# A change to a kernel

A Trainium2 kernel in raw Bass. Each change is traced through the code before it is run; then its result is given, and at the end why.

## The inputs

From the reference program:

~~~python
D_MODEL = 1024
BATCH = 1
SEQ = 256
DEPTH = 1
A_HEADS = 8
A_HEAD_DIM = 64
A_WIDTH = A_HEADS * A_HEAD_DIM
MOBA_BLOCK = 256
MOBA_TOPK = 3
MOBA_QCHUNK = 32
ROPE_THETA = 10000.0
B_HEADS = 4
B_HEAD_DIM = 128
B_WIDTH = B_HEADS * B_HEAD_DIM
MLSTM_CHUNK = 64
CONV_WIDTH = 4
D_FF = ((8 * D_MODEL + 3 * 256 - 1) // (3 * 256)) * 256
NORM_EPS = 1e-6
IN_SIZES = [A_WIDTH, A_WIDTH, A_WIDTH,
            2 * B_WIDTH,
            B_WIDTH, B_WIDTH,
            B_HEADS, B_HEADS,
            D_MODEL, D_MODEL]
IN_WIDTH = sum(IN_SIZES)
IN_SPLITS = [int(s) for s in np.cumsum(IN_SIZES)[:-1]]
DEPTH_2 = 2
CHUNK = 64
HEAD_DIM = 64
N_SELF_HEADS = 12
N_DIFF_HEADS = 6
N_MEM_HEADS = 4
N_MEM = 256
SELF_WIDTH = N_SELF_HEADS * HEAD_DIM
MEM_WIDTH = N_MEM_HEADS * HEAD_DIM
IN_WIDTH_2 = 3 * SELF_WIDTH + MEM_WIDTH
LEFT_CHUNKS = 8
BAND = (LEFT_CHUNKS + 1) * CHUNK
REL_CLIP = 128
N_REL = 2 * REL_CLIP + 1
Q_BLOCK = 128
D_FF_2 = 2816
EPS = 1e-6
NEG_INF = -1e30
N_MIXERS = 2
def setup_inputs(seed=0):
    out = dict(first_inputs(seed))
    for name, value in second_inputs(seed + 1).items():
        if name != "x":
            out[name + "_2"] = value
    return out
def setup_inputs(seed=0):
    import zlib
    import numpy as np
    out = dict(_drawn_inputs(seed))
    spreads = {}
    factors = {'norm_mix_g': 3.149,
     'b_igate': 64.0,
     'mlstm_norm_g': 6.111,
     'norm_ffn_g': 3.304,
     'ffn1_norm_2': 4.41,
     'mix_norm_2': 3.773,
     'mem_norm_2': 8.0,
     'mem_q_norm_2': 8.0,
     'mem_k_norm_2': 8.0,
     'a_q_norm_2': 8.0,
     'a_k_norm_2': 8.0,
     'a_rel_bias_2': 4.225,
     'b_q_norm_2': 8.0,
     'b_k_norm_2': 7.133,
     'b_lambda_k1_2': 5.093,
     'b_lambda_k2_2': 5.672,
     'b_subln_2': 51.632,
     'ffn2_norm_2': 5.145}
    for name, (base, spread) in spreads.items():
        noise = np.random.default_rng([zlib.crc32(name.encode()), seed]).standard_normal(out[name].shape)
        drawn = base * np.exp(spread * noise) if base else spread * noise
        out[name] = __import__('jax').numpy.asarray(drawn.astype(out[name].dtype))
    for name, factor in factors.items():
        out[name] = (out[name] * factor).astype(out[name].dtype)
    return out
~~~

## The kernel

This version passes the check below. Parts that the changes do not touch are left out, as marked.

~~~python
import math
from contextlib import ExitStack
import numpy as np
import concourse.bass as bass
from concourse import mybir
F32 = mybir.dt.float32
F32R = mybir.dt.float32r
I32 = mybir.dt.int32
ACT = mybir.ActivationFunctionType
ALU = mybir.AluOpType
AX_X = mybir.AxisListType.X
P = 128
SEQ = 256
DM = 1024
RT = SEQ // P
# ... lines 16 to 18 left out
AH, AD = 8, 64
# ... lines 20 to 24 left out
SW, MW = SH * HD, MH * HD
# ... lines 26 to 36 left out
MEMU = [96, 178]
# ... lines 38 to 46 left out
TURN_BANKS = {T_MIX: (4, 5, 6, 7), T_Y0: (4, 5, 2, 3), T_M0: (0, 1, 5, 7), T_M1: (0, 1, 5, 7)}
R_WO0, R_FF0, R_F1, R_WO1, R_F2, R_F3, R_WO2, R_F4 = range(8)
FFN_ROWS = [R_FF0, R_F1, R_F2, R_F3, R_F4]
def place(n, r):
    return 2 * n + r
FRS_READY = [1, 3, 4, 5, 6]
ITEMS = [("A", rt, a, -1) for rt in range(RT) for a in range(AH // 2)]
ITEMS += [("M", rt, a, -1) for rt in range(RT) for a in range(BH // 2)]
for _layer, _kinds in enumerate(("RXRR", "DXDD")):
    ITEMS += [(_kind, rt, a, _layer) for _kind in _kinds for rt in range(RT) for a in range(2)]
IT0 = [12, 28]
SOFT = np.cumsum([k != "M" for k, *_ in ITEMS]).tolist()
DIRECT = [layer == 0 for *_, layer in ITEMS]
NORMED = np.cumsum(DIRECT).tolist()
DIFF = np.cumsum([k == "D" for k, *_ in ITEMS]).tolist()
STREAM0 = 18
SLOTS = 60
Z_ORDER = (0, 3, 6, 9, 1, 4, 2, 5, 7, 8)
# ... lines 65 to 74 stand in the diff
Y_TURNS = {40: 0, 43: 1, 54: 2, 57: 3}
Y_OUT = {V_AT[0][4 * g + 3] + 1: g for g in range(4)}
Y_BANKS = (7, 0, 2, 0)
E0 = (2, 12)
SUB = {0: 0, 2: 1, 3: 2}
def tile_free(n):
    return ("cin", n - 5) if 6 <= n < 10 else ("stream", n + 1 if n < 6 else n - 3)
def turn_at(T, c):
# ... lines 83 to 88 stand in the diff
C_SEL = 1184
C_W = 1192
def shape_constants():
    c = np.zeros((P, C_W), np.float32)
    i = np.arange(P)
    c[:, C_ID:C_ID + P] = np.eye(P)
    c[:, C_MA + P:C_MA + 2 * P] = np.where(i[None, :] > i[:, None], MASKED, 0.0)
    c[:, C_TRI:C_TRI + P] = i[:, None] <= i[None, :]
    c[:, C_ONE:C_ONE + P] = 1.0
    half = AD // 2
    inv = np.float32(10000.0) ** (-np.arange(half, dtype=np.float32) / np.float32(half))
    for rt in range(RT):
        ang = ((rt * P + i).astype(np.float32)[:, None] * inv[None, :]).astype(np.float64)
        c[:, C_COS + rt * AD:C_COS + rt * AD + AD] = np.concatenate([np.cos(ang)] * 2, 1)
        c[:, C_SIN + rt * AD:C_SIN + rt * AD + AD] = np.concatenate([-np.sin(ang), np.sin(ang)], 1)
# ... lines 104 to 108 left out
def build(nc, t, out):
# ... lines 110 to 115 left out
    with ExitStack() as ctx:
# ... lines 117 to 123 left out
        xx = sb("xx", [P, KC, 2, SEQ], F32R)
# ... lines 125 to 129 left out
        memT = sb("memT", [P, KC, SEQ])
        work = sb("work", [P, 10752])
        sc = sb("sc", [P, 2, 512])
        pr = sb("pr", [P, 2, 512])
# ... lines 134 to 160 left out
        sums = sb("sums", [P, 2 * len(ITEMS)])
        nmax = sb("nmax", [P, 2 * len(ITEMS)])
        rec = sb("rec", [P, 48])
        cf = sb("cf", [P, 4])
        with nc.sbuf_tensor("first", [P, 2048], F32) as first, nc.sbuf_tensor("turned_a", [P, 2, 4, SEQ], F32R) as turned_a:
            qT, kT = turned_a[:, 0, :, :], turned_a[:, 1, :, :]
        heads_t = sb("heads_t", [P, 16, SEQ], F32R)
        ps = ctx.enter_context(nc.psum_tensor("ps", [P, 8, 512], F32))
# ... lines 169 to 178 left out
        qkb = region(5120, 2 * BH, SEQ)
        sga = region(7168, RT, DM)
        sgb = region(0, RT, DM, of=first)
        cin = region(0, 2 * BH, SEQ, of=first)
# ... lines 183 to 190 left out
        toep = region(6144, SH, SEQ)
        rt1 = region(6144, 512)
        rt2 = region(6656, 512)
        comb = region(9216, 2, SEQ)
        gain_fin = region(0, DM)
        a_lo = (hhi[:, :, :], hlo[:, :, :])
        def halves(v):
            return v.rearrange("p (a b) -> p a b", b=SEQ)
        def merged_at(b):
            v = slice(2 * b, 2 * b + 2)
            if b < 2:
                return xhi[:, v, :], xlo[:, v, :], 4 + b
            return halves(hhi[:, b - 2, :]), halves(hlo[:, b - 2, :]), b
        y_hi_at = (halves(hhi[:, 0, :]), halves(hhi[:, 1, :]), xhi[:, 4:6, :], xhi[:, 6:8, :])
        y_lo_at = (halves(hlo[:, 0, :]), halves(hlo[:, 1, :]), xlo[:, 4:6, :], xlo[:, 6:8, :])
        qmr = small[:, 136:144]
        def head_chunks(g, which, low):
            c = 8 * (g % 2) + (2 if which == "k" else 0) + (4 if low else 0)
            return heads_t[:, c:c + 2, :]
        rbc0, gate_t = memT[:, 0, :], memT[0:16, 2:4, :].rearrange("p a b -> p (a b)")
        rdg0 = memT[:, 1, :].rearrange("p (r c) -> p r c", r=RT)
        sil = pr[:, 0, :]
        hid = sc[:, 0, :]
        gsc = sc[:, 1, :]
        rsc, frs = small[:, 128:130], small[:, 130:132]
# ... lines 216 to 221 stand in the diff
            return gcol[:, KC * n + c:KC * n + c + 1]
        ident = cst[:, C_ID:C_ID + P]
        const_full, cst_full, wif_full = sem("const_full"), sem("cst_full"), sem("wif_full")
        ident_full, warm_ready = sem("ident_full"), sem("warm_ready")
        half_full = [sem(f"half_full{u}") for u in range(2)]
        half_hi, half_lo = sem("half_hi"), sem("half_lo")
        x_full = [sem(f"x_full{h}") for h in range(2)]
        raw_full = [sem(f"raw_full{s}") for s in range(3)]
        gain_full = sem("gain_full")
        mem_full, toep_full, rel_full, relx_full = sem("mem_full"), sem("toep_full"), sem("rel_full"), sem("relx_full")
        memT_full, mem_hi, mem_lo, tile_ready = sem("memT_full"), sem("mem_hi"), sem("mem_lo"), sem("tile_ready")
        y_tr, y_hi, y_lo, sub_ready = sem("y_tr"), sem("y_hi"), sem("y_lo"), sem("sub_ready")
        out_full = sem("out_full")
        hi_done, lo_done, unit_used = sem("hi_done"), sem("lo_done"), sem("unit_used")
# ... lines 236 to 251 left out
        sc_ready, sc_read, p_ready, comb_ready = sem("sc_ready"), sem("sc_read"), sem("p_ready"), sem("comb_ready")
        pT_ready, pT_evac, pv_ready, o_evac, pn_ready = sem("pT_ready"), sem("pT_evac"), sem("pv_ready"), sem("o_evac"), sem("pn_ready")
# ... lines 254 to 269 left out
        def _(sp):
            def fill(u, slot, src, a):
                if not isinstance(u, int) or u >= 3:
                    sp.wait_ge(lo_done, u - 2)
                sp.dma_start(raw[:, slot, :].rearrange("p (a b) -> p a b", a=a), src)\
                    .then_inc(raw_full[slot], 16)
            def cols(w, k0, nk, c0, n):
                return w.rearrange("(k p) n -> p k n", p=P)[:, k0:k0 + nk, bass.ds(c0, n)]
# ... lines 278 to 349 left out
        def _(pool):
            def load(dst, src):
                pool.dma_start(dst, src).then_inc(const_full, 16)
# ... lines 353 to 368 left out
            def norm(n):
                for c in [place(n, r) for r in range(RT)]:
                    pool.wait_ge(sq_done, 2 * c + 2)
                    pool.tensor_scalar(ms[:, c:c + 1], ss[:, 2 * c:2 * c + 1], ss[:, 2 * c + 1:2 * c + 2], EPS,
                                       ALU.add, ALU.add)\
# ... lines 374 to 377 left out
            def head_norm(e, n, size):
                pool.wait_ge(hss_ready, e + 1)
                pool.tensor_scalar(hms[:, e % 4, 0:n], hss[:, e % 4, 0:n], 1.0 / size, EPS, ALU.mult, ALU.add)\
# ... lines 381 to 384 left out
            def sub_norm(j):
                pool.wait_ge(sub_sq, j + 1)
                pool.tensor_scalar(gms[:, j, :], gss[:, j, :], 1.0 / (2 * HD), EPS, ALU.mult, ALU.add).then_inc(sub_ms, 1)
                pool.wait_ge(sub_ms, j + 1)
                pool.tensor_tensor(grs[:, j, :], gms[:, j, :], mhalf[:, :].to_broadcast([P, 4]), ALU.pow).then_inc(sub_rs, 1)
            def query_norm(e, r):
                pool.wait_ge(hss_ready, e + 1)
                pool.tensor_scalar(hms[:, e % 4, 0:MH], hss[:, e % 4, 0:MH], 1.0 / HD, EPS, ALU.mult, ALU.add)\
# ... lines 393 to 400 left out
            pool.tensor_scalar(ms[:, 0:2], ss[:, 0:2], EPS, None, ALU.add).then_inc(pool_ms, 2)
# ... lines 402 to 406 left out
            with nc.allow_non_contiguous_dma(reason="small"):
# ... lines 408 to 411 left out
                for n, v in enumerate(col):
# ... lines 413 to 415 left out
            for n, v in enumerate(["b_q_norm_2", "b_k_norm_2"]):
                load(headg[:, n, :], across(t[v][0]))
            for n, v in enumerate(["b_lambda_q1_2", "b_lambda_k1_2", "b_lambda_q2_2", "b_lambda_k2_2"]):
# ... lines 419 to 434 left out
            diagonals = bass.AP(tensor=relx.tensor, offset=0, ap=[[1, P], [512, SH], [1, SEQ]])
# ... lines 436 to 463 left out
        def _(act):
# ... lines 465 to 477 left out
            def square(n, src, r, ready=None):
                for h in range(2):
# ... lines 480 to 483 left out
                    act.activation(xn[:, r, v], src[:, r, v], ACT.Square, scale=DM ** -0.5,
                                   accum_out=ss[:, c:c + 1]).then_inc(sq_done, 1)
            def turned(T, parts=range(4)):
                for b in parts:
                    act.wait_ge(tr_ps, 4 * T + b + 1)
                    bank = TURN_BANKS[T][b]
                    act.activation(xhi[:, 2 * b:2 * b + 2, :], halves(ps[:, bank, :]), ACT.Copy)\
                        .then_inc(xhi_done, 2)
            def turned_gain(T, n, half, part=range(4)):
                for c in [4 * half + i for i in part]:
                    bank, a = turn_at(T, c)
# ... lines 495 to 498 left out
                    act.activation(xhi[:, c, :], ps[:, bank, a:a + SEQ], ACT.Copy, scale=gain_col(n, c))\
                        .then_inc(xhi_done, 1)
            def boundary(T, n, idx, u, sums_of):
                square(sums_of, res, 0, (res_done, 4 * idx))
                turned_gain(T, n, 0)
                hi(u + 1, (u + 1) % 3)
                turned_gain(T, n, 1)
                square(sums_of, res, 1, (res_done, 4 * idx + 2))
                hi(u + 2, (u + 2) % 3)
                if sums_of != n:
                    for r in range(RT):
                        square(n, res, r, (xn_ready, 2 * r))
            def head_square(e, src, n, scale=1.0):
                if e >= 2:
                    act.wait_ge(hss_ready, e - 1)
                act.activation(sq[:, e % 2, 0:n], src, ACT.Square, scale=scale).then_inc(hsq_ready, 1)
            def exps(i):
# ... lines 516 to 525 stand in the diff
            def evac_pT(i):
                kind, r, a, L = ITEMS[i]
                n = (1 if kind == "D" else 2) * (2 if kind == "X" else r + 1) * P
                bank = 6 if L < 0 else 0
                act.wait_ge(pT_ready, i + 1)
                if i >= 2:
                    act.wait_ge(pv_ready, i - 1)
                act.activation(pT[:, i % 2, 0:n], ps[:, bank, 0:n], ACT.Copy).then_inc(pT_evac, 1)
            def ffn(f, u0, follow):
                j0 = STEPS * f
                def silu(J):
                    act.wait_ge(g_scaled, J + 1)
                    if not isinstance(J, int) or J > 0:
                        act.wait_ge(h_mul, J)
                    act.activation(sil, gsc, ACT.Silu).then_inc(silu_done, 1)
                def gate_copy(J, u, bank=0):
# ... lines 542 to 544 left out
                    act.activation(halves(gsc), gate_parts(bank)[1], ACT.Copy).then_inc(gate_cross, 1)
                def up_copy(J, u):
# ... lines 547 to 549 left out
                    act.activation(halves(ups), gate_parts(2)[1], ACT.Copy).then_inc(up_cross, 1)
# ... lines 551 to 555 left out
                act.activation(rbc, ps[:, 6, 0:SEQ], ACT.Copy).then_inc(rb_ready, 1)
# ... lines 557 to 583 left out
            act.activation(cf[:, 3:4], mhalf[:, :], ACT.Square)
# ... lines 585 to 605 left out
            for u in range(PROJ):
                if u < PROJ - 1:
                    hi(u + 3, u % 3)
                if u == 1:
                    act.wait_ge(gate_dve, 2)
                    act.activation(small[:, 8:16], small[:, 0:8], ACT.Exp, scale=-1.0).then_inc(act_chain, 1)
# ... lines 612 to 621 left out
                if u == 2:
                    act.wait_ge(rb0_ps, 1)
                    act.activation(rbc0, ps[:, 6, 0:SEQ], ACT.Copy).then_inc(rb0_ready, 1)
# ... lines 625 to 630 left out
                if u == 6:
                    act.wait_ge(gate_dve, 7)
                    for r in range(RT):
                        for h in range(BH):
                            v = lw[:, h, 0:P] if r == 0 else lw[:, h, P:3 * P]
                            act.activation(v, v, ACT.Exp, bias=small[:, 40 + 4 * r + h:41 + 4 * r + h])
                    act.activation(small[:, 56:64], small[:, 48:56], ACT.Exp, scale=-1.0).then_inc(lw_exp, 1)
# ... lines 638 to 643 left out
                if u == 7:
                    act.wait_ge(lam_in, 2)
                    act.activation(lam[:, 2:4], lam[:, 0:2], ACT.Exp).then_inc(lam_out, 1)
# ... lines 647 to 670 left out
            for m in range(2):
                for b in range(2 * m, 2 * m + 2):
                    act.wait_ge(merged_ps, b + 1)
                    dst, _, bank = merged_at(b)
                    act.activation(dst, halves(ps[:, bank, :]), ACT.Copy).then_inc(merged_hi, 1)
# ... lines 676 to 688 left out
            for L in range(2):
                ffn(1 + 2 * L, FFU[1 + 2 * L], 2)
                u, e0, i0, base = MEMU[L], E0[L], IT0[L], STREAM0 + 12 * L
                T, n, idx = T_M0 + 3 * L, N_M0 + 3 * L, R_F1 + 3 * L
                def tile_out(k):
# ... lines 694 to 700 left out
                    row, src = rstd[:, c:c + 1], ps[:, DENSE_BANKS[k], :]
                    if s < 5:
                        v = slice(0, MW) if s == 0 else slice(256, 512) if s == 2 else slice(0, 512)
                        head_square(e0 + k, src[:, v], v.stop - v.start, row)
                    dst = kv[:, r, :] if s == 0 else z2[:, r, 512 * s - 512:512 * s]
                    act.activation(dst, src, ACT.Copy, scale=row).then_inc(stream_evac, 1)
# ... lines 707 to 722 left out
                for h in range(SLOTS):
                    if L == 0 and h in Y_OUT:
                        g = Y_OUT[h]
                        act.wait_ge(pv_ready, i0 + 4 * g + 4)
                        act.activation(y_hi_at[g], halves(ps[:, 1, :]), ACT.Copy).then_inc(y_hi, 1)
                    for i in items_at(S_AT[L], h - 1):
                        exps(i0 + i)
# ... lines 730 to 735 left out
                    for i in items_at(T_AT[L], h):
                        evac_pT(i0 + i)
                    if h < 48 and h % 8 in (5, 7):
                        tile_out(2 * (h // 8) + (h % 8 == 7))
                    if L == 1 and h - 1 in (V_AT[1][3], V_AT[1][11], V_AT[1][15]):
                        g = V_AT[1].index(h - 1) // 4
# ... lines 742 to 751 left out
                    if L == 1 and h in Y_TURNS:
                        g = Y_TURNS[h]
                        act.wait_ge(y_tr, g + 1)
                        act.activation(y_hi_at[g], halves(ps[:, Y_BANKS[g], :]), ACT.Copy,
# ... lines 756 to 763 left out
        def _(dve):
# ... lines 765 to 778 left out
            def scaled(n, src, dst, r):
# ... lines 780 to 783 left out
                for h in range(2):
                    v = slice(512 * h, 512 * h + 512)
                    dve.scalar_tensor_tensor(out=dst[:, r, v], in0=src[:, r, v], scalar=rstd[:, c:c + 1],
                                             in1=gain_fin[:, v], op0=ALU.mult, op1=ALU.mult)\
                        .then_inc(xn_ready, 1)
            def turned(T, parts=range(4)):
                for b in parts:
                    dve.wait_ge(xhi_done, KC * T + 2 * b + 2)
                    v = slice(2 * b, 2 * b + 2)
                    bank = TURN_BANKS[T][b]
                    dve.tensor_tensor(xlo[:, v, :], halves(ps[:, bank, :]), xhi[:, v, :], ALU.subtract)\
                        .then_inc(xlo_done, 2)
            def head_sum(e, n, size):
# ... lines 797 to 799 left out
                src = sq[:, e % 2, 0:n * size]
                dve.tensor_reduce(hss[:, e % 4, 0:n], src.rearrange("p (h d) -> p h d", d=size), AX_X, ALU.add)\
# ... lines 802 to 805 left out
            def turned_gain(T, n, half, part=range(4)):
                for c in [4 * half + i for i in part]:
                    bank, a = turn_at(T, c)
                    dve.wait_ge(xhi_done, KC * T + c + 1)
                    dve.scalar_tensor_tensor(out=xlo[:, c, :], in0=ps[:, bank, a:a + SEQ], scalar=gain_col(n, c),
# ... lines 811 to 826 left out
            def residual(idx, u_last, factor, r, banks=(4, 6), parts=range(2)):
                for h in parts:
# ... lines 829 to 833 left out
                    dve.scalar_tensor_tensor(out=res[:, r, v], in0=ps[:, banks[r] + h, :], scalar=factor,
                                             in1=res[:, r, v], op0=ALU.mult, op1=ALU.add).then_inc(res_done, 1)
            def rotate(v, h, cos, sin, t1, t2):
# ... lines 837 to 843 left out
                                       ALU.mult))
                return dve.tensor_tensor(v, t1[:, 0:n], t2[:, 0:n], ALU.add)
            def rotate_pair(v, r):
                cos = ropes[:, 0, r, :, :].unsqueeze(2).to_broadcast([P, 2, 4, HD])
                dve.tensor_tensor(rt1.rearrange("p (n h d) -> p n h d", n=2, h=4), v.rearrange("p (n h d) -> p n h d", n=2, h=4),
                                  cos, ALU.mult)
                swapped = v.rearrange("p (n h two d) -> p n h two d", n=2, h=4, two=2)[:, :, :, ::-1, :]
                sin = ropes[:, 1, r, :, :].rearrange("p n (two d) -> p n two d", two=2).unsqueeze(2)
                ins = dve.tensor_tensor(rt2.rearrange("p (n h two d) -> p n h two d", n=2, h=4, two=2), swapped,
                                        sin.to_broadcast([P, 2, 4, 2, HD // 2]), ALU.mult)
                link(ins)
                return dve.tensor_tensor(v, rt1, rt2, ALU.add)
            def blocks(v):
                return v.rearrange("p (a b) -> p a b", b=P)
            def scores(i):
# ... lines 859 to 866 stand in the diff
                        dve.wait_ge(lw_exp, 1)
                    for e in range(2):
                        h = 2 * a + e
                        v = lw[:, h, off:off + nk]
                        ins = dve.tensor_tensor_reduce(out=v, in0=ps[:, bank + e, 0:nk], in1=v, scale=BD ** -0.5,
                                                       scalar=0.0, op0=ALU.mult, op1=ALU.add,
# ... lines 873 to 880 stand in the diff
                for e in range(2):
                    if kind == "R":
                        mask = toep[:, 4 * max((i - IT0[L]) // 4 - 1, 0) + 2 * a + e, ::-1][:, SEQ - nk:SEQ]
                    elif kind != "X":
                        c = (C_MA if kind == "A" else C_MB) + SEQ - nk
                        mask = cst[:, c:c + nk]
                    scale = hrs[:, n % 12, 2 * a + e:2 * a + e + 1] if kind == "D" else -1.0
# ... lines 888 to 900 stand in the diff
            def normalise(i):
# ... lines 902 to 908 stand in the diff
            def combine(i):
                kind, r, a, L = ITEMS[i]
                if kind != "D":
                    return
                nk = P * (r + 1)
                c, k = comb[:, i % 2, 0:nk], 2 * (i % 2)
                dve.wait_ge(p_ready, SOFT[i])
                link(dve.reciprocal(cf[:, k:k + 1], sums[:, 2 * i + 1:2 * i + 2]))
# ... lines 917 to 924 stand in the diff
                    dve.wait_ge(gate_cross, J + 1)
                    dve.tensor_tensor(halves(gsc), gate_parts(bank)[0], halves(gsc), ALU.add).then_inc(gate_sum, 1)
                def gate_scaled(J):
                    dve.wait_ge(gate_sum, J + 1)
                    dve.tensor_tensor(halves(gsc), halves(gsc), rbc.unsqueeze(1).to_broadcast([P, 2, SEQ]), ALU.mult)\
                        .then_inc(g_scaled, 1)
                def up_add(J):
                    dve.wait_ge(up_cross, J + 1)
                    dve.tensor_tensor(halves(ups), gate_parts(2)[0], halves(ups), ALU.add).then_inc(up_sum, 1)
                def hidden(J):
                    dve.wait_ge(up_sum, J + 1)
                    dve.wait_ge(silu_done, J + 1)
                    if not isinstance(J, int) or J > 0:
                        dve.wait_ge(h_ready, J)
                    dve.tensor_tensor(hid, sil, ups, ALU.mult).then_inc(h_mul, 1)
# ... lines 940 to 979 left out
            dve.memset(pr[:, 0, 0:P], 0.0).then_inc(warm_ready, 1)
# ... lines 981 to 992 left out
            dve.tensor_tensor_reduce(out=xn[:, 1, :], in0=res[:, 1, :], in1=res[:, 1, :], scale=1.0 / DM, scalar=0.0,
                                     op0=ALU.mult, op1=ALU.add, accum_out=ss[:, 1:2]).then_inc(sq_done, 2)
# ... lines 995 to 1007 left out
            def conv(j):
# ... lines 1009 to 1011 left out
                for d in range(1, CONV):
                    c = 8 * (CONV - 1 - d) + j
                    ins = dve.scalar_tensor_tensor(out=o[:, d:SEQ], in0=x[:, 0:SEQ - d], scalar=cw[:, c:c + 1],
                                                   in1=o[:, d:SEQ], op0=ALU.mult, op1=ALU.add)
# ... lines 1016 to 1018 left out
            for u in range(PROJ):
# ... lines 1020 to 1028 left out
                if u in (5, 6):
                    for b in range(2):
                        n = 2 * (u - 5) + b
                        dve.wait_ge(qk_sb, n + 1)
                        src = (qT, kT)[u - 5][:, 2 * b:2 * b + 2, :].rearrange("p a b -> p (a b)")
                        dve.scalar_tensor_tensor(out=a_lo[u - 5][:, b, :], in0=ps[:, 4 + n, :],
                                                 scalar=SCALE if u == 5 else 1.0, in1=src,
# ... lines 1036 to 1040 left out
                if QKB <= u < VB:
# ... lines 1042 to 1044 left out
                    dve.tensor_tensor(cin[:, 2 * j:2 * j + 2, :], halves(ps[:, (6 + j) % 4, :]),
                                      rbc0.unsqueeze(1).to_broadcast([P, 2, SEQ]), ALU.mult).then_inc(cin_done, 1)
                if u == 0:
# ... lines 1048 to 1050 left out
                    for r in range(RT):
                        ins = dve.scalar_tensor_tensor(out=gates[:, r, :], in0=ps[:, 4, 8 * r:8 * r + 8],
                                                       scalar=rstd[:, r:r + 1], in1=bif[:, :], op0=ALU.mult, op1=ALU.add)
# ... lines 1054 to 1065 left out
                if u == 4:
                    dve.wait_ge(gate_ps, 5)
                    tri = cst[:, C_MA + P:C_MA + 2 * P].unsqueeze(1).to_broadcast([P, 2, P])
                    for b in range(2):
                        a = ps[:, 6 + b, :].rearrange("p (h s) -> p h s", h=2)
                        w = lw[:, 2 * b:2 * b + 2, :]
                        dve.tensor_tensor(w[:, :, 0:P], a[:, :, 0:P], tri, ALU.add)
                        dve.tensor_copy(w[:, :, P:2 * P], a[:, :, 0:P])
                        ins = dve.tensor_tensor(w[:, :, 2 * P:3 * P], a[:, :, P:2 * P], tri, ALU.add)
# ... lines 1075 to 1079 left out
                    dve.tensor_tensor(small[:, 48:56], small[:, 88:96], small[:, 112:120], ALU.add)\
# ... lines 1081 to 1133 left out
                if u == 7:
# ... lines 1135 to 1139 left out
                    for n in range(2):
                        dve.tensor_tensor_reduce(out=lamv[:, 2 * n, :], in0=lamv[:, 2 * n, :], in1=lamv[:, 2 * n + 1, :],
                                                 scale=1.0, scalar=0.0, op0=ALU.mult, op1=ALU.add,
# ... lines 1143 to 1151 left out
                    dve.tensor_scalar(trig[:, 1, :], ang, 1 / TWO_PI, 0.0, ALU.mult, ALU.add)
                    link(dve.tensor_scalar(trig[:, 2, :], ang, 1 / TWO_PI, 0.25, ALU.mult, ALU.add))
                    link(dve.tensor_scalar(trig[:, 1:3, :], trig[:, 1:3, :], ROUND, -ROUND, ALU.add, ALU.add))
                    for n in range(2):
                        src = ang
                        for part in (PI_1, PI_2, PI_3):
                            link(dve.scalar_tensor_tensor(out=trig[:, 3 + n, :], in0=trig[:, 1 + n, :], scalar=-part,
                                                          in1=src, op0=ALU.mult, op1=ALU.add))
                            src = trig[:, 3 + n, :]
                    link(dve.tensor_scalar(trig[:, 4, :], trig[:, 4, :], math.pi / 2, None, ALU.add))
# ... lines 1162 to 1164 left out
                if u == 8:
                    dve.wait_ge(lam_out, 1)
                    link(dve.tensor_tensor(lam[:, 5:6], lam[:, 3:4], lam[:, 2:3], ALU.subtract))
                    dve.tensor_scalar(lam[:, 4:5], lam[:, 5:6], -LAM_INIT, None, ALU.add)
# ... lines 1169 to 1183 left out
            def merge(half, r):
# ... lines 1185 to 1187 left out
                dve.tensor_tensor(sc[:, r, :], ps[:, PROJ_BANKS[2 * half] + r, :], sga[:, r, v], ALU.mult)
                link(dve.tensor_tensor(pr[:, r, :], ps[:, PROJ_BANKS[2 * half + 1] + r, :], sgb[:, r, v], ALU.mult))
                dve.tensor_tensor(sc[:, r, :], sc[:, r, :], pr[:, r, :], ALU.add).then_inc(merged_sum, 1)
            def merged_rest(b):
                dve.wait_ge(merged_hi, b + 1)
                h, l, bank = merged_at(b)
                dve.tensor_tensor(l, halves(ps[:, bank, :]), h, ALU.subtract).then_inc(merged_lo, 1)
# ... lines 1195 to 1212 left out
            for L in range(2):
                ffn(1 + 2 * L, FFU[1 + 2 * L], 2)
                u, e0, i0, base = MEMU[L], E0[L], IT0[L], STREAM0 + 12 * L
# ... lines 1216 to 1222 left out
                def heads_rest(h):
# ... lines 1224 to 1227 left out
                    dve.scalar_tensor_tensor(out=head_chunks(g, which, True), in0=ps[:, 7, :].rearrange("p (a b) -> p a b", b=SEQ),
# ... lines 1229 to 1231 left out
                def y_rest(g):
                    dve.wait_ge(y_hi, 4 * L + g + 1)
                    dve.scalar_tensor_tensor(out=y_lo_at[g], in0=halves(ps[:, Y_BANKS[g] if L else 1, :]),
# ... lines 1235 to 1249 left out
                def group_out(g):
                    i, c = i0 + 4 * g, 16 + 8 * (g % 2)
                    heads, size = (2, 2 * HD) if ITEMS[i][0] == "D" else (4, HD)
# ... lines 1253 to 1255 left out
                    dve.wait_ge(p_ready, SOFT[i + 3])
# ... lines 1257 to 1277 left out
                for h in range(SLOTS):
                    if h in (4, 8):
                        turned_gain(T, n, h // 8)
                    if L == 0 and h == S_AT[0][0]:
                        dve.wait_ge(toep_ready, 1)
                    if L == 1 and h - 2 in S_AT[1][0:4]:
                        combine(i0 + S_AT[1].index(h - 2))
                    if h - 1 in HEAD_TURNS:
                        heads_rest(h - 1)
                    if 0 <= h - 1 < 40 and (h - 1) % 8 in (5, 7):
                        k = 2 * ((h - 1) // 8) + ((h - 1) % 8 == 7)
                        head_sum(e0 + k, MH if k // 2 in (0, 2) else 8, HD)
                    if L == 1:
                        for g in (0, 2, 3):
                            if h == V_AT[1][4 * g + 3] + 3:
                                differential_norm(g)
                    for r, d in enumerate((9, 10)):
                        if h >= d and (h - d) % 8 == 0 and (h - d) // 8 in (0, 1, 3, 4):
                            head_scale(2 * ((h - d) // 8) + r)
                    if L == 1 and h - 1 in Y_TURNS:
# ... lines 1298 to 1307 stand in the diff
                            group_out(i // 4)
                    if L == 1 and h - 1 in S_AT[1][8:]:
                        combine(i0 + S_AT[1].index(h - 1))
                    if L == 1 and (h - 1) // 8 in (1, 3, 4) and (h - 1) % 8 in (5, 7):
                        rotated(2 * ((h - 1) // 8) + ((h - 1) % 8 == 7))
                    if h >= 2 and (h + 6) % 4 < 2:
                        lo_half(u + (h + 6) // 4, (h + 6) % 4)
                boundary(T_F2 + 3 * L, N_F2 + 3 * L, R_WO1 + 3 * L, WO[1 + L] + 3, None, FFU[2 + 2 * L])
                if L == 0:
                    ffn(2, FFU[2], 2)
                    boundary(T_F3, N_F3, R_F2, FFU[2] + 32, 2, FFU[3])
                else:
                    ffn(4, FFU[4], 1)
                    dve.wait_ge(frs_ready, FRS_READY[4])
                    for r in range(RT):
                        residual(R_F4, FFU[4] + 32, frs[:, r:r + 1], r)
        @block.tensor
        def _(pe):
# ... lines 1326 to 1331 left out
            def x(k, a=0, n=SEQ):
                return xhi[:, k, a:a + n], xlo[:, k, a:a + n]
            def turn_part(T, b, src):
                for c in (2 * b, 2 * b + 1):
                    for r in range(RT):
                        a = 256 * (c % 2) + P * r
                        ins = pe.transpose(ps[:, TURN_BANKS[T][b], a:a + P], src[:, r, P * c:P * c + P], ident)
                ins.then_inc(tr_ps, 1)
            def turn_rows(T, r, parts, done):
                pe.wait_ge(res_done, done)
                for b in parts:
                    first = 4 * (b // 2) + b % 2
                    for c in (first, first + 2):
                        bank, a = turn_at(T, c)
                        a += P * r
                        ins = pe.transpose(ps[:, bank, a:a + P], res[:, r, P * c:P * c + P], ident)
                    if r == RT - 1:
                        ins.then_inc(tr_ps, 1)
            def against_both(bank, slot, n, k, start):
                both = xx[:, k, :, :].rearrange("p a b -> p (a b)")
                return pe.matmul(ps[:, bank + n, :], whi[:, slot, 256 * k + P * n:256 * k + P * n + P], both,
                                 start=start, stop=False)
            def against_first(bank, slot, n, k, stop):
                return pe.matmul(ps[:, bank + n, 0:SEQ], wlo[:, slot, 256 * k + P * n:256 * k + P * n + P], xhi[:, k, :],
# ... lines 1356 to 1369 left out
            def column_unit(u, slot, bank):
                pe.wait_ge(hi_done, u + 1)
                for n in range(2):
                    for k in range(KC):
                        against_both(bank, slot, n, k, k == 0)
                pe.wait_ge(lo_done, u + 1)
                for n in range(2):
                    for k in range(KC):
                        ins = against_first(bank, slot, n, k, k == KC - 1)
# ... lines 1379 to 1385 left out
            def narrow(u, slot, bank, T=None):
                pe.wait_ge(lo_done, u + 1)
                for n in range(2):
                    for k in range(KC):
                        if T is not None and n == 0:
                            pe.wait_ge(xlo_done, KC * T + k + 1)
                        ins = three(ps[:, bank, 256 * n:256 * n + 256], w(slot, 256 * k + P * n, P), x(k),
# ... lines 1393 to 1468 left out
                gate_up(j0 + 10, u0 + 29, (u0 + 29) % 3)
                if f in (1, 3):
                    down_step(j0 + 9, u0 + 31, (u0 + 31) % 3, 1)
                    last_one(u0 + 32, (4, 6), hidden(0), (h_ready, j0 + 11))
                else:
                    last_two(u0 + 31, (4, 6), (hidden(1), hidden(0)), [(h_ready, j0 + 10), (h_ready, j0 + 11)],
                             next_T, FFN_ROWS[f])
            def item_scores(i):
                kind, r, a, L = ITEMS[i]
                nk = SEQ if kind == "X" else P * (r + 1)
                if L < 0 and i > 0:
                    pe.wait_ge(sc_read, i)
                if L >= 0:
                    j = i - IT0[L]
# ... lines 1483 to 1494 stand in the diff
                        continue
                    v = slice(HD * e, HD * e + HD)
                    if kind == "A":
                        q, k = qT[v, a, P * r:P * r + P], kT[v, a, 0:nk]
                        ql = a_lo[0][v, a // 2, 256 * (a % 2) + P * r:256 * (a % 2) + P * r + P]
                        kl = a_lo[1][v, a // 2, 256 * (a % 2):256 * (a % 2) + nk]
                    else:
                        q, ql = [head_chunks(g, "q", low)[v, a, P * r:P * r + P] for low in (False, True)]
                        k, kl = [head_chunks(g, "k", low)[v, a, 0:nk] for low in (False, True)]
                    ins = three(o, (q, ql), (k, kl), True, True)
                ins.then_inc(sc_ready, 1)
            def item_turn(i):
                kind, r, a, L = ITEMS[i]
                nb = 2 if kind == "X" else r + 1
                if kind == "M":
                    pe.wait_ge(sc_read, i + 1)
                elif kind == "D":
                    pe.wait_ge(comb_ready, DIFF[i])
                elif DIRECT[i]:
                    pe.wait_ge(pn_ready, NORMED[i])
                else:
                    pe.wait_ge(p_ready, SOFT[i])
                bank = 6 if L < 0 else 0
                if i > 0:
                    pe.wait_ge(pT_evac, i)
                if L == 1 and i - IT0[L] == 8:
                    pe.wait_ge(y_lo, 4 * L + 2)
                for e in range(1 if kind == "D" else 2):
                    for b in range(nb):
                        if kind == "M":
                            src = lw[:, 2 * a + e, P * (r + b):P * (r + b) + P]
# ... lines 1526 to 1532 stand in the diff
            def item_pv(i):
                kind, r, a, L = ITEMS[i]
                nb = 2 if kind == "X" else r + 1
                pe.wait_ge(pT_evac, i + 1)
                if i in (4, 8):
                    pe.wait_ge(o_evac, i // 4)
                if i == 10:
                    pe.wait_ge(mh_ready, 1)
                if L >= 0:
                    g, base = (i - IT0[L]) // 4, STREAM0 + 12 * L
                    if g != 1:
                        pe.wait_ge(stream_evac, base + (5 if g == 0 else 11) + r)
                    if g > 0 and (i - IT0[L]) % 4 == 0:
                        if L == 0:
# ... lines 1547 to 1563 left out
                for e in range(1 if kind == "D" else 2):
                    h = a if kind == "D" else 2 * a + e
                    size = P if kind in "MD" else HD
                    bank, col = (7, size * h) if L < 0 else (1, 256 * r + size * h)
                    for b in range(nb):
# ... lines 1569 to 1575 left out
                        ins = pe.matmul(ps[:, bank, col:col + size], pT[:, i % 2, c:c + P], v,
                                        start=(b == 0), stop=(b == nb - 1))
                ins.then_inc(pv_ready, 1)
            def idle(n):
                for _ in range(n):
                    pe.matmul(ps[:, 0, 0:P], pr[:, 0, 0:P], pr[:, 0, 0:P], start=True, stop=True)
            pe.wait_ge(warm_ready, 1)
            idle(8)
            def turn_x(half):
                pe.wait_ge(x_full[half], 16 * RT)
                for b in (2 * half, 2 * half + 1):
                    for c in (2 * half + b, 2 * half + b + 2):
                        bank, a = turn_at(T_MIX, c)
                        for r in range(RT):
                            ins = pe.transpose(ps[:, bank, a + P * r:a + P * r + P], res[:, r, P * c:P * c + P], ident)
# ... lines 1591 to 1618 left out
            for u in range(PROJ):
# ... lines 1620 to 1642 left out
                if u == 1:
# ... lines 1644 to 1647 left out
                    for r in range(RT):
                        for part in range(2):
                            a = SEQ * part + P * r
# ... lines 1651 to 1704 left out
            def merged_turn(half):
                pe.wait_ge(merged_sum, 2 * half + 2)
                for b in (2 * half, 2 * half + 1):
                    for c in range(2):
                        for r in range(RT):
                            a = 256 * c + P * r
                            cc = 2 * (b % 2) + c
                            ins = pe.transpose(ps[:, merged_at(b)[2], a:a + P], sc[:, r, P * cc:P * cc + P], ident)
# ... lines 1713 to 1746 left out
            for L in range(2):
                ffn(1 + 2 * L, FFU[1 + 2 * L], T_F1 + 3 * L, R_FF0 if L == 0 else R_F2)
                u, base, i0, T, idx = MEMU[L], STREAM0 + 12 * L, IT0[L], T_M0 + 3 * L, R_F1 + 3 * L
# ... lines 1750 to 1786 left out
                def turn_heads(h):
# ... lines 1788 to 1798 left out
                    src = kv[:, :, 0:MW] if c0 is None else z2[:, :, c0:c0 + 256]
                    for c in range(2):
                        for r in range(RT):
                            a = 256 * c + P * r
                            ins = pe.transpose(ps[:, 7, a:a + P], src[:, r, P * c:P * c + P], ident)
                    ins.then_inc(tr_heads, 1)
                def turn_product(g):
# ... lines 1806 to 1811 left out
                    if g == 2:
                        pe.wait_ge(sc_read, i0 + 16)
# ... lines 1814 to 1819 left out
                for h in range(SLOTS):
# ... lines 1821 to 1826 left out
                    for i in items_at(S_AT[L], h):
                        item_scores(i0 + i)
                    for i in items_at(V_AT[L], h):
                        item_pv(i0 + i)
                    for i in items_at(T_AT[L], h):
                        item_turn(i0 + i)
# ... lines 1833 to 1844 left out
def kernel(**inputs):
# ... lines 1846 to 1852 left out
    for L in range(2):
# ... lines 1854 to 1859 left out
    given["mem_t"] = np.asarray(inputs["mem_2"])[0].reshape(SEQ, KC, P).transpose(2, 1, 0)
# ... lines 1861 to 1864 left out
    out = nc.dram_tensor("out", (1, SEQ, DM), F32, kind="ExternalOutput").ap()
# ... lines 1866 to 1868 left out
~~~

## The check

Each version is built for the chip and then run in the instruction-level simulator with its race detector on. The run must end, and the outputs must be finite and agree with the reference within bounds. A version can fail by a data race, a semaphore race, a deadlock, NaN or inf, wrong values, a read of memory that it has not written, or a refusal by the build. The simulator fills memory that was never written with NaN and refuses most reads of bytes that still belong to an earlier tile.

## Change 1, to the kernel above

~~~diff
--- before.py
+++ after.py
@@ -65,10 +65,12 @@
 Z_Q, Z_K, Z_V = (0, 768, 1024, 1536), (256, None, 1280, 1792), (512, None, 2048, 2304)
 OUT_ROWS = (0, 3, 1, 2)
 DENSE_BANKS = (2, 3, 6, 4, 5, 6, 4, 5, 6, 4, 5, 6)
-S_AT = (25, 27, 29, 31, 33, 35, 37, 39, 43, 44, 46, 47, 48, 49, 50, 51)
-S_AT = (S_AT, S_AT)
-T_AT = [tuple(h + (3 if i < (8, 4)[L] else 2) for i, h in enumerate(S_AT[L])) for L in range(2)]
-V_AT = (tuple(h + (2 if i >= 12 else 1) for i, h in enumerate(T_AT[0])), tuple(h + 1 for h in T_AT[1]))
+S_AT = ((25, 25, 30, 30, 35, 35, 40, 40, 43, 43, 46, 46, 48, 48, 51, 51),
+        (25, 27, 29, 31, 33, 35, 37, 39, 43, 44, 46, 47, 48, 49, 50, 51))
+T_AT = ((28, 29, 33, 34, 38, 39, 43, 44, 46, 47, 49, 50, 51, 52, 54, 55),
+        tuple(h + (3 if i < 4 else 2) for i, h in enumerate(S_AT[1])))
+V_AT = ((30, 30, 35, 35, 40, 40, 45, 45, 48, 48, 51, 51, 53, 53, 56, 56), tuple(h + 1 for h in T_AT[1]))
+PAIRED = (True, False)
 HEAD_TURNS = {16: (1, "k"), 21: (0, "k"), 23: (0, "q"), 26: (1, "q"), 36: (2, "k"), 38: (2, "q"), 44: (3, "k"), 46: (3, "q")}
 HEAD_COUNT = {h: n for n, h in enumerate(sorted(HEAD_TURNS))}
 HEADS_THERE = (3, 4, 6, 8)
@@ -83,6 +85,9 @@
     return TURN_BANKS.get(T, range(4))[2 * (c // 4) + c % 2], SEQ * (c % 4 // 2)
 def items_at(slots, h):
     return [i for i, at in enumerate(slots) if at == h]
+def s_place(i):
+    L = ITEMS[i][3]
+    return (SEQ * (i % 2), i - i % 2 + 2) if L >= 0 and PAIRED[L] else (0, i + 1)
 def s_bank(i):
     return 4 if ITEMS[i][3] < 0 else 2
 C_ID, C_MA, C_TRI, C_ONE, C_COS, C_SIN, C_MB, C_INV = 0, 128, 384, 512, 640, 768, 896, 1152
@@ -216,6 +221,8 @@
         rbc = sq[:, 0, 0:SEQ]
         rdg = sq[:, 1, 0:SEQ].rearrange("p (r c) -> p r c", r=RT)
         ups = pr[:, 1, :]
+        def maps(i):
+            return (sc, pr)[i % 4 // 2][:, i % 2, :]
         def gate_parts(bank):
             return ps[:, bank:bank + 2, 0:SEQ], ps[:, bank:bank + 2, SEQ:2 * SEQ]
         def gain_col(n, c):
@@ -516,10 +523,8 @@
                 kind, r, a, L = ITEMS[i]
                 nk = SEQ if kind == "X" else P * (r + 1)
                 act.wait_ge(sc_read, i + 1)
-                if i >= 2:
-                    act.wait_ge(pT_ready, i - 1)
                 for e in range(2):
-                    ins = act.activation(pr[:, i % 2, 256 * e:256 * e + nk], sc[:, i % 2, 256 * e:256 * e + nk], ACT.Exp,
+                    ins = act.activation(maps(i)[:, 256 * e:256 * e + nk], maps(i)[:, 256 * e:256 * e + nk], ACT.Exp,
                                          bias=nmax[:, 2 * i + e:2 * i + e + 1], scale=-1.0,
                                          accum_out=sums[:, 2 * i + e:2 * i + e + 1])
                 ins.then_inc(p_ready, 1)
@@ -859,8 +864,8 @@
                 kind, r, a, L = ITEMS[i]
                 nk = SEQ if kind == "X" else P * (r + 1)
                 bank = s_bank(i)
-                s = ps[:, bank:bank + 2, 0:nk]
-                dve.wait_ge(sc_ready, i + 1)
+                s = ps[:, bank:bank + 2, s_place(i)[0]:s_place(i)[0] + nk]
+                dve.wait_ge(sc_ready, s_place(i)[1])
                 if kind == "M":
                     off = P if r else 0
                     if i == 8:
@@ -873,8 +878,8 @@
                                                        accum_out=small[:, 64 + 4 * r + h:65 + 4 * r + h])
                     ins.then_inc(sc_read, 1)
                     return
-                if i >= 2:
-                    dve.wait_ge(p_ready, SOFT[i - 2])
+                if i >= 4:
+                    dve.wait_ge(pT_ready, i - 3)
                 if kind == "D":
                     n = E0[L] + 2 * {0: 1, 2: 3, 3: 4}[(i - IT0[L]) // 4] + r
                     dve.wait_ge(hrs_ready, n + 1)
@@ -888,13 +893,13 @@
                     if kind == "X":
                         dve.wait_ge(hrs_ready, E0[L] + 4 + r + 1)
                         zero = cst[:, C_MA:C_MA + P].unsqueeze(1).to_broadcast([P, 2, P])
-                        ins = dve.tensor_tensor_reduce(out=blocks(sc[:, i % 2, 256 * e:256 * e + nk]), in0=zero,
+                        ins = dve.tensor_tensor_reduce(out=blocks(maps(i)[:, 256 * e:256 * e + nk]), in0=zero,
                                                        in1=blocks(s[:, e, :]),
                                                        scale=qmr[:, MH * r + 2 * a + e:MH * r + 2 * a + e + 1],
                                                        scalar=3.0e38, op0=ALU.add, op1=ALU.min,
                                                        accum_out=nmax[:, 2 * i + e:2 * i + e + 1])
                         continue
-                    ins = dve.tensor_tensor_reduce(out=sc[:, i % 2, 256 * e:256 * e + nk], in0=s[:, e, :], in1=mask,
+                    ins = dve.tensor_tensor_reduce(out=maps(i)[:, 256 * e:256 * e + nk], in0=s[:, e, :], in1=mask,
                                                    scale=scale, scalar=3.0e38, op0=ALU.add, op1=ALU.min,
                                                    accum_out=nmax[:, 2 * i + e:2 * i + e + 1])
                 ins.then_inc(sc_read, 1)
@@ -902,7 +907,7 @@
                 kind, r, a, L = ITEMS[i]
                 nk = SEQ if kind == "X" else P * (r + 1)
                 total = sums[:, 2 * i:2 * i + 2]
-                v = halves(pr[:, i % 2, :])[:, :, 0:nk]
+                v = halves(maps(i))[:, :, 0:nk]
                 dve.wait_ge(p_ready, SOFT[i])
                 link(dve.reciprocal(total, total))
                 dve.tensor_tensor(v, v, total.unsqueeze(2).to_broadcast([P, 2, nk]), ALU.mult).then_inc(pn_ready, 1)
@@ -917,8 +922,8 @@
                 link(dve.scalar_tensor_tensor(out=cf[:, k + 1:k + 2], in0=sums[:, 2 * i:2 * i + 1], scalar=lam[:, 4:5],
                                               in1=cf[:, k:k + 1], op0=ALU.mult, op1=ALU.mult))
                 dve.wait_ge(pT_ready, i - 1)
-                dve.scalar_tensor_tensor(out=c, in0=pr[:, i % 2, 256:256 + nk], scalar=cf[:, k + 1:k + 2],
-                                         in1=pr[:, i % 2, 0:nk], op0=ALU.mult, op1=ALU.add).then_inc(comb_ready, 1)
+                dve.scalar_tensor_tensor(out=c, in0=maps(i)[:, 256:256 + nk], scalar=cf[:, k + 1:k + 2],
+                                         in1=maps(i)[:, 0:nk], op0=ALU.mult, op1=ALU.add).then_inc(comb_ready, 1)
             def ffn(f, u0, follow):
                 j0 = STEPS * f
                 def gate_add(J, bank=0):
@@ -1298,10 +1303,11 @@
                         y_rest(Y_TURNS[h - 1])
                     if L == 0 and h in Y_OUT:
                         y_rest(Y_OUT[h])
+                    if L == 0:
+                        for i in items_at(T_AT[0], h + 1):
+                            normalise(i0 + i)
                     for i in items_at(S_AT[L], h):
                         scores(i0 + i)
-                    if L == 0 and h - 1 in S_AT[0]:
-                        normalise(i0 + S_AT[0].index(h - 1))
                     if L == 1 and h in V_AT[1]:
                         i = items_at(V_AT[1], h)[-1]
                         if i % 4 == 3:
@@ -1483,12 +1489,12 @@
                     g = j // 4
                     if j % 4 == 0:
                         pe.wait_ge(heads_lo, 8 * L + HEADS_THERE[g])
-                    if j >= 1:
+                    if j >= 1 and not (PAIRED[L] and i % 2):
                         pe.wait_ge(sc_read, i)
                 if i == 8:
                     pe.wait_ge(qkb_ready, 1)
                 for e in range(2):
-                    o = ps[:, s_bank(i) + e, 0:nk]
+                    o = ps[:, s_bank(i) + e, s_place(i)[0]:s_place(i)[0] + nk]
                     if kind == "M":
                         lhs, rhs = qkb[:, 2 * a + e, P * r:P * r + P], qkb[:, BH + 2 * a + e, 0:nk]
                         ins = pe.matmul(o, lhs, rhs, start=True, stop=True)
@@ -1526,7 +1532,7 @@
                         elif kind == "D":
                             src = comb[:, i % 2, P * b:P * b + P]
                         else:
-                            src = pr[:, i % 2, 256 * e + P * b:256 * e + P * b + P]
+                            src = maps(i)[:, 256 * e + P * b:256 * e + P * b + P]
                         c = P * (e * nb + b)
                         ins = pe.transpose(ps[:, bank, c:c + P], src, ident)
                 ins.then_inc(pT_ready, 1)
~~~

### Trace

1. Hunks in order.
   - Schedule: new `S_AT`, `T_AT`, `V_AT` for layer 0, and `PAIRED`. Layer 1 is restated.
   - `s_place(i)`: column offset in banks 2 and 3, and the `sc_ready` value.
   - `maps(i)`: a view of `sc` or `pr`.
   - `exps`: in place on `maps(i)`; the wait on `pT_ready` is removed.
   - `scores`: PSUM slice and `sc_ready` value from `s_place`; the `p_ready` wait becomes `pT_ready, i - 3` for `i >= 4`; output to `maps(i)`.
   - `normalise`, `combine`: operands on `maps(i)`.
   - DVE slot loop: `normalise` moves ahead of `scores`, keyed by `T_AT[0]`.
   - `item_scores`: no `sc_read` wait for odd items of a paired layer; output offset.
   - `item_turn`: source `maps(i)`.

2. Item numbers: A is 0 to 7, M is 8 to 11, layer 0 is 12 to 27, layer 1 is 28 to 43. Layer 1's tables: `T_AT[1]` adds 3 for i < 4 and 2 after, and V is T+1. The old code gave `(8, 4)[1]` = 4 and V = T+1. Layer 1's timing is therefore unchanged.

3. `s_place`. Item 12 gives (0, 14), 13 gives (256, 14), 14 gives (0, 16), 27 gives (256, 28). The largest slice is 256+256 = 512 columns, one bank. Layer 1 and L < 0 give (0, i+1), as before. Since 12 is even, pairs are (12,13), (14,15) and so on, each with one kind and one r.

4. Can PE write bank 2 or 3 while DVE reads it? Item 12 is written, then 13 with no wait. DVE's `scores(12)` waits `sc_ready` >= 14, so both are finished. PE's item 14 waits `sc_read` >= 14, so both reads are finished. The last pair is the same: DVE waits 28, and PE's item 26 waits `sc_read` 26. No overlap, so no bank conflict.

5. Does item 13's `start=True` harm item 12? It clears written-bits of the whole bank on its quadrants, but not data, as the Trainium skill's PSUM page says. Item 12's group in that bank is already complete, since `three(o, ..., True, True)` finishes before item 13 issues. Item 12's columns keep their values and nothing is accumulated into them later. Half e uses partitions `HD*e` and bank 2+e, so two row tiles never meet in one bank. Closed.

6. Could the pair wait deadlock? PE issues 12 and 13 in the same slot; only j % 4 == 0 carries the `heads_lo` wait, and 13's `sc_read` wait is gone. DVE's wait for 14 is therefore reachable.

7. `maps`: i % 4 of 0, 1, 2, 3 gives `sc0`, `sc1`, `pr0`, `pr1`. The reuse distance is 4. DVE waits `pT_ready` >= i-3, meaning item i-4 has been transposed. Unless item i-4 is an M item, which does not use `maps`, that transpose waited `pn_ready`, `p_ready` or `comb_ready`, so exps, normalise or combine of i-4 are complete too. For item 4, `pT_ready` >= 1 covers item 0. The removed wait in `exps` is therefore replaced: ACT's in-place write follows `sc_read` i+1, after DVE has passed this wait.

8. Does the new DVE wait create a cycle in the projection phase, whose slots are left out? Previously `scores(i)` waited for `exps(i-2)`, which waited `pT_ready` i-3. The same dependency already existed transitively, so no new edge appears for items 4 to 7. M items return before the wait. Item 12 waits `pT_ready` 9, which item 8 supplies long before.

9. Other users of `sc` and `pr`. `sil`, `ups`, `hid`, `gsc` are `pr0`, `pr1`, `sc0`, `sc1`. Before item 12 DVE consumed `sil` and `ups` in `hidden` after `silu_done` and `up_sum`. DVE's last read of `hid`, in `split`, precedes the `h_ready` that PE waits for before its item 12 scores, and DVE waits for those. After item 27, ACT's `gate_copy` writes `gsc`, which PE's transpose of item 25 now reads. Its wait lines are left out, but it reads gate products from PSUM, and PE completes matmuls in order after that transpose. In `merge`, `sc` was last read by PE for items 4 and 5, `pr` for 6 and 7; `pr` already had PE as reader, and 4 and 5 are earlier. The `idle` reads of `pr[:, 0, 0:P]` at the start precede the `sc_ready` that item 2's write waits on.

10. Layer 0 dependencies by slot, j = i - 12:
    - j0: scores PE/DVE 25, exps 26, normalise 27 (T = 28), turn 28, evac 28, pv 30.
    - j5: scores 35, exps 36, normalise 38, turn 39, pv 40.
    - j12: scores 48, exps 49, normalise 50, turn 51, pv 53.
    - j15: scores 51, exps 52, normalise 54, turn 55, pv 56.
    
    Each consumer comes no earlier than its producer. For j10 it is 46, 47, 48, 49, 51. `T_AT[0]` rises strictly, so `pn_ready` increments in `NORMED` order.

11. Buffer waits of DVE in those slots: j4 at 35 needs j0 turned (28). j8 at 43 needs j4 (38). j12 at 48 needs j8 (46), and j13 needs j9 (47). j14 at 51 needs j10 (49), j15 needs j11 (50). All are earlier slots. Layer 1: j4 at 33 needs 28, j12 at 48 needs 45.

12. `pT` has two halves; `evac_pT(i)` waits `pv_ready` i-1. j2 at 33 needs pv j0 at 30. j8 at 46 needs j6 at 45. j10 at 49 needs j8 at 48. The tight case is j12: its evac at 51 needs pv j10, also slot 51. PE issues `item_pv` before `item_turn` in a slot, and that pv needs the evac of j10 at 49. No cycle.

13. Bank 1 and `Y_OUT`: V+1 gives 36, 46, 52, 57, all below 60. ACT waits `pv_ready` for the group, and DVE waits `y_hi`. The next groups' first pv are at 40, 48, 53, after `y_rest` at 36, 46, 52. The wait itself is in left-out lines, under the unchanged `g > 0` test. Group 2 writes `xhi[:, 4:6]` at 52, after the streamed tiles, whose last evacuation is slot 47. pv for j8 at 48 needs `stream_evac` base+11 (ACT slot 45); j10 needs base+12 (slot 47).

14. Head chunks: g = 2 overwrites g = 0 from slot 36, whose last scores are at 30. g = 3 overwrites g = 1 from 44, whose last scores are at 40. Group 3 needs eight `heads_lo`; the last comes in DVE slot 47, before scores at 48. Group 2 needs six by 43, and they come by 39. Query scaling for X needs `hrs_ready` 7 at slot 35 and 8 at 40; the sums are at DVE slots 22 and 24.

15. Layer 1 `combine` reads `maps(i)` after `p_ready`; j3's combine is in slot 33, before `scores` of j4 in the same slot. A later writer of those bytes still waits on the transpose, hence on `comb_ready`. `normalise` is linked between reciprocal and multiply, and its in-place operand waits `p_ready` SOFT[i]. PE reads after `pn_ready`. All operands on `maps(i)` are fp32 SBUF slices, legal for ACT, DVE and the transpose.

16. Forecast: no fault found. The riskiest new access is item 13's write beside item 12's unread scores in banks 2 and 3. It closes on `dve.wait_ge(sc_ready, s_place(i)[1])` with value i+2 for even items, and PE's `sc_read` wait at each even item. The remaining doubt lies in left-out lines of the slot loops and the users of y after them.

Verdict before the run: it passes the check (chance of passing: 88 in 100).

### Result

The version passed the check. It also gave the right result on a Trainium2 chip.

## Why change 1 passed

A near version deadlocked:

~~~text
DeadlockException: Deadlock detected!
simulate(): machine quiescent with 60 timeline(s) still parked — deadlock:
  core 0 I-1684: parked on SemWait { wait: SyncWait { sync_type: semaphore, id: 180, ant_name: Some("pT_ready"), wait_mode: sem_ge_imm, wait_value: Some(24), wait_reg: None }, receive_overhead_ns: 8 }
  core 0 I-312: parked on SemWait { wait: SyncWait { sync_type: semaphore, id: 129, ant_name: Some("lo_done"), wait_mode: sem_ge_imm, wait_value: Some(111), wait_reg: None }, receive_overhead_ns: 0 }
[cut]
~~~

From that version to this one (the hunks that bear on the fault; 5 others are left out):

~~~diff
--- before.py
+++ after.py
@@ -222,4 +222,6 @@
         rdg = sq[:, 1, 0:SEQ].rearrange("p (r c) -> p r c", r=RT)
         ups = pr[:, 1, :]
+        def maps(i):
+            return (sc, pr)[i % 4 // 2][:, i % 2, :]
         def gate_parts(bank):
             return ps[:, bank:bank + 2, 0:SEQ], ps[:, bank:bank + 2, SEQ:2 * SEQ]
@@ -522,8 +524,6 @@
                 nk = SEQ if kind == "X" else P * (r + 1)
                 act.wait_ge(sc_read, i + 1)
-                if i >= 2:
-                    act.wait_ge(pT_ready, i - 1)
                 for e in range(2):
-                    ins = act.activation(pr[:, i % 2, 256 * e:256 * e + nk], sc[:, i % 2, 256 * e:256 * e + nk], ACT.Exp,
+                    ins = act.activation(maps(i)[:, 256 * e:256 * e + nk], maps(i)[:, 256 * e:256 * e + nk], ACT.Exp,
                                          bias=nmax[:, 2 * i + e:2 * i + e + 1], scale=-1.0,
                                          accum_out=sums[:, 2 * i + e:2 * i + e + 1])
@@ -879,6 +879,6 @@
                     ins.then_inc(sc_read, 1)
                     return
-                if i >= 2:
-                    dve.wait_ge(p_ready, SOFT[i - 2])
+                if i >= 4:
+                    dve.wait_ge(pT_ready, i - 3)
                 if kind == "D":
                     n = E0[L] + 2 * {0: 1, 2: 3, 3: 4}[(i - IT0[L]) // 4] + r
~~~

The weak place is ACT's order inside one layer 0 slot: `exps` comes before `evac_pT`. Items 22, 23 and 25 have scores at slots 46, 46 and 48, and turns at 49, 50 and 52.

In the near version `exps(25)`, at ACT slot 49, held `act.wait_ge(pT_ready, i - 1)`, that is 24. Only `item_turn(23)`, at PE slot 50, supplies 24, and it first needs `pe.wait_ge(pT_evac, i)` with 23. That comes from `evac_pT(22)`, queued behind `exps(25)` on ACT. The message's `pT_ready` wait for 24 fits this cycle. It does not name the engine, so I-1684 being `exps(25)` is likely. `lo_done` 111 is likely downstream.

This version removes that wait. `maps` gives each item other than the M items in-place storage in one of four halves of `sc` and `pr`, and reuse is guarded on DVE by `dve.wait_ge(pT_ready, i - 3)`. Item 25 needs 22, supplied by item 21's turn at slot 47, before its scores at 48.

In the kernel before the change the old wait was harmless: item 23 turned at 49, `evac_pT(22)` ran at 48, and `exps(25)` ran at 50. The deciding rule is in the code and the skill: ACT's queue is strict FIFO, so no wait may depend on a later instruction of that queue.

The trace in hindsight. The forecast was right. Steps 7 and 11 decided it: reuse at distance four, with every required turn in an earlier slot. Step 12 checked evacuation against `item_pv`, but no step set `exps` against the later `evac_pT` of the same slot, the edge the near version broke.

Step 5 is false in "finishes before item 13 issues": the TensorE page says a next matmul is issued while the earlier one drains; matmuls start and complete in program order, which still protects item 12.

Step 16 is false in "at each even item": the `sc_read` wait stands under `if j >= 1`, so item 12, with j = 0, has none there. Item 12 has no earlier paired item in banks 2 and 3 to protect, and the even items from 14 to 26 do wait.

Steps 9 and 13 leaned on left-out lines, for `gate_copy` and for the group wait. The simulator and the correct chip result meet those doubts for the runs made.

To carry over. When score slots are paired and buffers rotate, check for each ACT wait on a PE count whether PE's instruction needs an evacuation queued later on ACT, using the slot numbers of both.
